# A change to a kernel

A Trainium2 kernel in raw Bass. Each change is traced through the code before it is run; then its result is given, and at the end why.

## The inputs

From the reference program:

~~~python
D_MODEL = 1024
BATCH = 1
SEQ = 256
DEPTH = 1
GRID_W = 64
CTX_LEN = 256
N_MIXERS = 2
CONV_WIDTH = 3
GLA_HEADS = 4
GLA_DK_TOT = D_MODEL // 2
GLA_DV_TOT = D_MODEL
GLA_DK = GLA_DK_TOT // GLA_HEADS
GLA_DV = GLA_DV_TOT // GLA_HEADS
GLA_GATE_RANK = 16
GLA_TAU = 16.0
GLA_CHUNK = 64
D_FF = -(-8 * D_MODEL // (3 * 256)) * 256
N_ADA = 6
EPS = 1e-6
DEPTH_2 = 2
D_FF_2 = 2816
N_NORMS = 6
HEAD_DIM = 64
CONV_CH = 512
CONV_K = 31
SWA_HQ = 8
SWA_HKV = 2
SWA_G = SWA_HQ // SWA_HKV
WINDOW = 128
BLK = 128
FOX_H = 16
AB_IN = 2 * CONV_CH + SWA_HQ * HEAD_DIM + 2 * SWA_HKV * HEAD_DIM
AB_OUT = CONV_CH + SWA_HQ * HEAD_DIM
FOX_IN = 3 * FOX_H * HEAD_DIM + FOX_H
FOX_OUT = FOX_H * HEAD_DIM
NEG = -1e30
_drawn_inputs = setup_inputs
def setup_inputs(seed=0):
    out = dict(first_inputs(seed))
    for name, value in second_inputs(seed + 1).items():
        if name != "x":
            out[name + "_2"] = value
    return out
def setup_inputs(seed=0):
    import zlib
    import numpy as np
    out = dict(_drawn_inputs(seed))
    spreads = {}
    factors = {'norm1_g': 3.016, 'norm2_g': 6.493, 'conv_ln_b_2': 2.976}
    for name, (base, spread) in spreads.items():
        noise = np.random.default_rng([zlib.crc32(name.encode()), seed]).standard_normal(out[name].shape)
        drawn = base * np.exp(spread * noise) if base else spread * noise
        out[name] = __import__('jax').numpy.asarray(drawn.astype(out[name].dtype))
    for name, factor in factors.items():
        out[name] = (out[name] * factor).astype(out[name].dtype)
    return out
~~~

## The kernel

This version passes the check below. Parts that the changes do not touch are left out, as marked.

~~~python
from contextlib import ExitStack
import concourse.bass as bass
from concourse import mybir
ALU = mybir.AluOpType
ACT = mybir.ActivationFunctionType
F32 = mybir.dt.float32
F32R = mybir.dt.float32r
AX_X = mybir.AxisListType.X
P = 128
SEQ = 256
TOKT = SEQ // P
D = 1024
KT = D // P
# ... lines 14 to 17 left out
FF = 2816
FCH = 256
NCH = FF // FCH
FFN_UNITS = 3 * NCH
# ... lines 22 to 30 left out
FOX_H = 16
GRID_W = 64
CONV, FFN0, FFN1, AB, FFN2, FFN3, FOX, FFN4 = range(8)
# ... lines 34 to 54 left out
NORMED = (CONV, FFN0)
# ... lines 56 to 80 left out
def block_program(nc, out, **w):
# ... lines 82 to 103 left out
    with ExitStack() as ctx:
        def sb(name, shape, dt=F32):
            return ctx.enter_context(nc.sbuf_tensor(name, shape, dt))
        def sem(name):
            return ctx.enter_context(nc.semaphore(name))
        ps = ctx.enter_context(nc.psum_tensor("ps", [P, 8, 512], F32))
# ... lines 110 to 114 left out
        xn = sb("xn", [P, TOKT, D])
        xT_pair = sb("xT_pair", [P, 2, KT, SEQ], F32R)
        xT_hi, xT_lo = xT_pair[:, 0, :, :], xT_pair[:, 1, :, :]
        yT_hi = sb("yT_hi", [P, KT, SEQ], F32R)
        yT_lo = sb("yT_lo", [P, KT, SEQ], F32R)
        act_pair = sb("act_pair", [P, 2 * TOKT, FCH])
        sil = act_pair[:, 0:TOKT, :]
        hid = act_pair[:, TOKT:2 * TOKT, :]
        hT_hi = sb("hT_hi", [P, 2, SEQ], F32R)
        hT_lo = sb("hT_lo", [P, 2, SEQ], F32R)
        rows = sb("rows", [P, 4, D])
        ident = sb("ident", [P, P])
# ... lines 127 to 209 left out
        x_landed = [sem(f"x_landed{i}") for i in range(TOKT)]
# ... lines 211 to 241 left out
        ada_row_a = sem("ada_row_a")
# ... lines 243 to 245 left out
        y_tok0 = sem("y_tok0")
# ... lines 247 to 256 left out
        x_mid = sem("x_mid")
        gained = sem("gained")
# ... lines 259 to 265 left out
        xT_hi_ok = sem("xT_hi_ok")
        xT_ok = sem("xT_ok")
        rows_landed = sem("rows_landed")
        out_landed = sem("out_landed")
        up_tok0 = sem("up_tok0")
        sil_done = sem("sil_done")
        hid_done = sem("hid_done")
# ... lines 273 to 278 stand in the diff
        gate_ok = sem("gate_ok")
        sil_wide = sem("sil_wide")
        up_rest_ok = sem("up_rest_ok")
        up_sum = sem("up_sum")
        hid_wide = sem("hid_wide")
        r_ps = sem("r_ps")
# ... lines 285 to 353 left out
        WIDE_BANK = (2, 3, 0, 1)
# ... lines 355 to 367 left out
        def _(sp):
# ... lines 369 to 384 left out
            def load_rows(s):
# ... lines 386 to 390 left out
                sp.dma_start(rows[:, 1, :], post).then_inc(rows_landed, 16)
                if s + 1 in NORMED:
                    sp.dma_start(rows[:, 0, :], norm_row(*PRE_ROW[s + 1])).then_inc(rows_landed, 16)
# ... lines 394 to 456 left out
            sp.dma_start(rows[:, 0, :], w["norm2_g"].to_broadcast([P, D])).then_inc(g2_row_landed, 16)
# ... lines 458 to 511 left out
            for t in range(TOKT):
# ... lines 513 to 516 left out
            sp.wait_ge(out_landed, 16 * 2 * TOKT)
        @block.tensor
        def _(pe):
            def product(o, a_hi, a_lo, b_hi, b_lo, first, last):
                pe.matmul(o, a_hi, b_lo, start=first, stop=False, skip_group_check=True)
                pe.matmul(o, a_hi, b_hi, start=False, stop=False, skip_group_check=True)
                return pe.matmul(o, a_lo, b_hi, start=False, stop=last, skip_group_check=True)
# ... lines 524 to 526 left out
            def tok(t):
                return slice(t * P, (t + 1) * P)
            def turn_x(s, t):
                if s in NORMED:
                    pe.wait_ge(xn_done, xn_count(s, t))
                for h in range(2):
                    if s == FFN1:
                        pe.wait_ge(x_mid, 2 * t + h + 1)
# ... lines 535 to 538 left out
                    for k in range(4):
                        tr = pe.transpose(ps[:, turn_bank(s, t, h), tok(k)], (xn if s in NORMED else x)[:, t, tok(4 * h + k)], ident[:, :])
                    tr.then_inc(xT_ps, 1)
            def keep_warm(count, bank=3):
                for _ in range(count):
                    pe.matmul(ps[:, bank, 0:P], ones[:, :], ones[:, :], start=True, stop=True)
            def fresh_hi(s, n, h, t, bank):
                hi, lo = unit(n)
                pe.wait_ge(xT_hi_ok, 4 * s + 2 * t + h + 1)
                for k in range(4):
                    c = slice(k * 512, (k + 1) * 512)
                    x_k = xT_hi[:, 4 * h + k, tok(t)]
                    pe.matmul(ps[:, bank, :], x_k, lo[:, c], start=h == 0 and k == 0, stop=False, skip_group_check=True)
                    pe.matmul(ps[:, bank, :], x_k, hi[:, c], start=False, stop=False, skip_group_check=True)
            def fresh_lo(s, n, h, t, bank):
                hi, _ = unit(n)
                pe.wait_ge(xT_ok, 4 * s + 2 * t + h + 1)
                for k in range(4):
                    mm = pe.matmul(ps[:, bank, :], xT_lo[:, 4 * h + k, tok(t)], hi[:, k * 512:(k + 1) * 512], start=False,
                                   stop=h == 1 and k == 3, skip_group_check=True)
                return mm
            def first_units(s, banks):
# ... lines 561 to 563 left out
                fresh_hi(s, n, 0, 0, banks[0])
                fresh_lo(s, n, 0, 0, banks[0])
                fresh_hi(s, n + 1, 1, 0, banks[0])
                turn_x(s, 1)
                mm = fresh_lo(s, n + 1, 1, 0, banks[0])
                if s in FFNS:
                    mm.then_inc(up_tok0, 1)
                fresh_hi(s, n, 0, 1, banks[1])
                fresh_lo(s, n, 0, 1, banks[1]).then_inc(w_used, 1)
            def second_unit(s, bank):
                fresh_hi(s, BASE[s] + 1, 1, 1, bank)
                fresh_lo(s, BASE[s] + 1, 1, 1, bank).then_inc(w_used, 1)
            def up_part(n, k0, t, j=0):
                hi, lo = unit(n, j)
                for k in range(4):
                    c = slice(k * 512, (k + 1) * 512)
                    mm = product(ps[:, t, :], xT_hi[:, k0 + k, tok(t)], xT_lo[:, k0 + k, tok(t)], hi[:, c], lo[:, c],
                                 k0 + k == 0, k0 + k == KT - 1)
                return mm
            def turn_hid(bank):
                for f in range(2):
                    for t in range(TOKT):
                        tr = pe.transpose(ps[:, bank, f * SEQ + t * P:f * SEQ + (t + 1) * P], hid[:, t, tok(f)], ident[:, :])
                tr.then_inc(hT_ps, 1)
            def turn_r(s):
                pe.wait_ge(x_rstd, 2 * x_event(s) + 2)
                for t in range(TOKT):
                    c = 2 * x_event(s) + t
                    tr = pe.transpose(ps[:, 5, tok(t)], stat[:, 2, c:c + 1].to_broadcast([P, P]), ident[:, :])
                tr.then_inc(r_ps, 1)
            def wide_part(n, u, blocks, j=0):
                hi, lo = unit(n, j)
                for b in blocks:
                    bank = WIDE_BANK[b]
                    cols = [slice(k * 512 + b * P, k * 512 + (b + 1) * P) for k in range(4)]
                    for k in range(4):
                        pe.matmul(ps[:, bank, 0:SEQ], lo[:, cols[k]], xT_hi[:, 4 * u + k, :], start=u == 0 and k == 0, stop=False,
                                  skip_group_check=True)
                    for k in range(4):
                        mm = pe.matmul(ps[:, bank, :].rearrange("p (s c) -> p s c", s=2), hi[:, cols[k]], xT_pair[:, :, 4 * u + k, :],
                                       start=False, stop=u == 1 and k == 3, skip_group_check=True)
                return mm
            def down_part(n, aT_hi, aT_lo, k0, t, first, last, j=0, ks=(0, 1), quick=False):
                hi, lo = unit(n, j)
                for k in ks:
                    for h in range(2):
                        c = slice(k * D + h * 512, k * D + (h + 1) * 512)
                        mm = product(ps[:, 4 + 2 * t + h, :], aT_hi[:, k0 + k, tok(t)], aT_lo[:, k0 + k, tok(t)],
                                     hi[:, c], lo[:, c], first and k == 0, last and k == 1)
                        if quick and k == 1 and h == 0:
                            mm.then_inc(y_first, 1)
                return mm
            def ffn(s):
# ... lines 617 to 622 left out
                def wide_end(j):
                    wide_part(n, 1, (0, 1), j).then_inc(gate_ps, 1)
                    wide_part(n, 1, (2, 3), j).then_inc(w_used, 1)
                    pe.wait_ge(hT_ok, NCH * f + j)
                    down_part(n + 1, hT_hi, hT_lo, 0, 0, isinstance(j, int), False, j)
                    down_part(n + 1, hT_hi, hT_lo, 0, 1, isinstance(j, int), False, j).then_inc(w_used, 1)
                wide_part(n - 1, 0, (0, 1), 1)
                pe.wait_ge(hid_done, 4 * f + 2)
                wide_part(n - 1, 0, (2, 3), 1).then_inc(w_used, 1)
                turn_hid(4)
                if s in FOLDED:
                    turn_r(s)
                wide_end(1)
                with pe.Fori(2, NCH - 1) as i:
                    pe.wait_ge(gate_sum, v - 1 + i)
                    wide_part(n - 1, 0, (0, 1), i)
                    pe.wait_ge(up_sum, v - 1 + i)
                    wide_part(n - 1, 0, (2, 3), i).then_inc(w_used, 1)
                    wide_end(i)
                last = n + FFN_UNITS - 1
                pe.wait_ge(gate_sum, v + WIDE)
                pe.wait_ge(up_sum, v + WIDE)
                if s == FFN0:
                    pe.wait_ge(ada_p_done, ADA_CH)
                    gate_row(0)
                up_part(last - 3, 0, 0)
                up_part(last - 3, 0, 1).then_inc(w_used, 1)
                up_part(last - 2, 4, 0).then_inc(up_tok0, 1)
                up_part(last - 2, 4, 1).then_inc(w_used, 1)
                if s == FFN0:
                    pe.wait_ge(ada_row_a, 3)
                    gate_row(1)
                pe.wait_ge(hT_ok, NCH * (f + 1) - 1)
                down_part(last - 1, hT_hi, hT_lo, 0, 0, False, False, ks=(0,))
# ... lines 657 to 664 stand in the diff
                    turn_x(s + 1, 0)
                down_part(last, yT_hi, yT_lo, 0, 1, False, True, ks=(1,), quick=(s, 1) in QUICK).then_inc(w_used, 1)
            def channel_ks(i, bank, u, hi, lo, k):
                for c in range(4):
                    w_k = [v[:, k * 512 + c * P:k * 512 + (c + 1) * P] for v in (hi, lo)]
                    mm = product(ps[:, bank + c // 2, (c % 2) * SEQ:(c % 2 + 1) * SEQ], *w_k,
# ... lines 671 to 674 left out
            def channel_unit(i, bank, u):
                hi, lo = unit(BASE[CONV] + i)
                for k in range(4):
                    channel_ks(i, bank, u, hi, lo, k)
# ... lines 679 to 687 left out
            def column_sums(bank, pieces, k0):
                for j in range(2):
                    for h in range(2):
                        g = 2 * j + h
                        mm = pe.matmul(ps[32 * g:32 * g + 32, bank, :], cond32[:, k0 + j, :],
# ... lines 693 to 716 left out
            def token_part(n, second, bank, t):
                hi, lo = unit(n)
                for k in range(4):
                    c = slice(k * 512, (k + 1) * 512)
                    kt = 4 * second + k
                    mm = product(ps[:, bank, :], xT_hi[:, kt, tok(t)], xT_lo[:, kt, tok(t)], hi[:, c], lo[:, c],
                                 kt == 0, kt == KT - 1)
                return mm
            def pair_part(n, h, bank):
                hi, lo = unit(n)
                for k in range(4 * h, 4 * h + 4):
                    for c in range(2):
                        w_k = [v[:, k * 256 + c * P:k * 256 + (c + 1) * P] for v in (hi, lo)]
                        mm = product(ps[:, bank, c * SEQ:(c + 1) * SEQ], *w_k, xT_hi[:, k, :], xT_lo[:, k, :],
# ... lines 731 to 753 left out
            def turn_probs(s, i):
                pe.wait_ge(p_done, first_item[s] + i + 1)
                for g in range(2):
                    for b in range(3):
                        tr = pe.transpose(ps[:, item_bank(i) + g, tok(b)], p_of[s][:, i % 2, g, tok(b)], ident[:, :])
                tr.then_inc(pT_psd, 1)
# ... lines 760 to 771 left out
            pe.transpose(ps[:, 5, 0:KT], cond_rows[:, :], ident[0:KT, 0:KT]).then_inc(c_ps, 1)
            keep_warm(18, bank=7)
            pe.wait_ge(cond32_ok, 1)
            for t in range(TOKT):
                pe.wait_ge(xn_done, t + 1)
                for k in range(KT):
                    tr = pe.transpose(ps[:, k // 2, (k % 2) * SEQ + t * P:(k % 2) * SEQ + (t + 1) * P], xn[:, t, tok(k)], ident[:, :])
                    if t == 1 and k % 2:
                        tr.then_inc(xT_ps, 1)
# ... lines 781 to 786 left out
            pe.transpose(ps[:, 7, 0:P], par_rows[:, 1, :], ident[:, :]).then_inc(par_ps, 1)
# ... lines 788 to 831 left out
            for i, tk in ((0, 0), (0, 1), (1, 0), (1, 1), (2, 0), (3, 0), (2, 1), (3, 1)):
# ... lines 833 to 836 left out
                elif i == 3:
                    mm.then_inc(y_tok0, 1)
# ... lines 839 to 850 left out
            def turn_mix_r(s, bank):
                pe.wait_ge(x_rstd, 2 * x_event(s) + 2)
                for t in range(TOKT):
                    tr = pe.transpose(ps[:, bank, tok(t)], token_factor(s, t).to_broadcast([P, P]), ident[:, :])
                tr.then_inc(mix_r_ps, 1)
# ... lines 856 to 859 left out
            def turn_glu(t):
                pe.wait_ge(evac_v, 5 + t)
                for c in range(CCT):
                    tr = pe.transpose(ps[:, t, tok(c)], sig[:, t, tok(c)], ident[:, :])
                tr.then_inc(glu_ps, 1)
# ... lines 865 to 878 left out
            for t in range(TOKT):
                tr = pe.transpose(ps[:, 3, SEQ + t * P:SEQ + (t + 1) * P], v_chan[:, tok(t)], ident[:, :])
            tr.then_inc(vT_ps, 1)
# ... lines 882 to 912 left out
            for t in range(TOKT):
                for c in range(CCT):
                    tr = pe.transpose(ps[:, 6 + t, tok(c)], acc31[:, c, tok(t)], ident[:, :])
                tr.then_inc(ln_ps, 1)
# ... lines 917 to 924 left out
            for t in range(TOKT):
                for c in range(CCT):
                    tr = pe.transpose(ps[:, 6 + c // 2, (c % 2) * SEQ + t * P:(c % 2) * SEQ + (t + 1) * P],
                                      ln_y[:, t, tok(c)], ident[:, :])
                tr.then_inc(lnT_ps, 1)
# ... lines 930 to 932 left out
            down_part(n + 7, yT_hi, yT_lo, 4, 1, True, False).then_inc(w_used, 1)
            down_part(n + 8, yT_hi, yT_lo, 6, 1, False, False).then_inc(w_used, 1)
            pe.wait_ge(yT_ok, 3)
            down_part(n + 9, yT_hi, yT_lo, 0, 0, False, False)
            down_part(n + 10, yT_hi, yT_lo, 2, 0, False, True).then_inc(y_tok0, 1)
            down_part(n + 9, yT_hi, yT_lo, 0, 1, False, False).then_inc(w_used, 1)
            down_part(n + 10, yT_hi, yT_lo, 2, 1, False, True, ks=(0,))
            turn_x(FFN2, 0)
            down_part(n + 10, yT_hi, yT_lo, 2, 1, False, True, ks=(1,)).then_inc(w_used, 1)
# ... lines 942 to 979 left out
            for t in range(TOKT):
                tr = pe.transpose(ps[:, 0, SEQ + t * FOX_H:SEQ + (t + 1) * FOX_H], cT[0:FOX_H, tok(t)], ident[0:FOX_H, 0:FOX_H])
            tr.then_inc(zf_p, 1)
# ... lines 983 to 994 left out
            def out_part(u, t, ks=(0, 1)):
                pe.wait_ge(oT_ok, 4 + 2 * (u - 12) + ks[-1] + 1)
# ... lines 997 to 1001 left out
                elif u == 15:
                    mm.then_inc(y_tok0, 1)
# ... lines 1004 to 1030 left out
        def _(act):
# ... lines 1032 to 1036 left out
            def split(n, j=0, wait_used=True):
# ... lines 1038 to 1044 left out
                if g is None:
                    act.activation(w_hi[:, slot_of(n), :], raw[:, slot_of(n), :], ACT.Copy).then_inc(hi_ready, 1)
# ... lines 1047 to 1063 left out
            def root_y(b, t):
# ... lines 1065 to 1067 left out
                act.wait_ge(w_used if t else y_tok0, weight_count(y_unit(b)) if t else b + 1)
# ... lines 1069 to 1073 left out
            def quick_root(b, t):
# ... lines 1075 to 1080 left out
                act.wait_ge(w_used if t else y_tok0, weight_count(y_unit(b)) if t else b + 1)
# ... lines 1082 to 1104 left out
            def between(b, func=None):
# ... lines 1106 to 1112 left out
                def summed_square(t):
                    c = 2 * FINAL_EVENT + t
                    act.wait_ge(x_mid, 2 * t + 2)
                    act.activation(tmp[:, t, :], x[:, t, :], ACT.Square, scale=D ** -0.5,
                                   accum_out=stat[:, 0, c:c + 1]).then_inc(x_sq, 1)
                def gained_square(t):
                    c = 2 * x_event(s) + t
                    act.wait_ge(gained, t + 1)
# ... lines 1121 to 1124 left out
                if b == CONV:
                    act.wait_ge(ada_row_a, 2)
# ... lines 1127 to 1164 left out
            def ffn(s):
                f, n = ffn_index(s), BASE[s]
                v = weight_count(n)
                def gates(j):
                    for t in range(TOKT):
# ... lines 1170 to 1176 left out
                def turned(j, bank, dst):
                    act.wait_ge(hT_ps, 2 * f + (2 if j else 1))
                    act.activation(dst, ps[:, bank, :].rearrange("p (f c) -> p f c", f=2), ACT.Copy).then_inc(hT_hi_ok, 1)
                def wide(j):
                    split(n + 2, j)
                    act.wait_ge(gate_ps, WIDE * f + j)
                    act.activation(gate_rest, ps[:, 2:4, SEQ:2 * SEQ], ACT.Copy).then_inc(gate_rest_ok, 1)
# ... lines 1184 to 1189 left out
                    act.activation(up_rest, ps[:, 0:2, SEQ:2 * SEQ], ACT.Copy).then_inc(up_rest_ok, 1)
# ... lines 1191 to 1193 left out
                    act.activation(hT_hi[:, :, :], hid, ACT.Copy).then_inc(hT_hi_ok, 1)
# ... lines 1195 to 1197 left out
                if s == FFN0:
# ... lines 1199 to 1202 left out
                if s in FOLDED:
                    act.wait_ge(r_ps, f)
                    act.activation(r_cols, ps[:, 5, 0:SEQ], ACT.Copy).then_inc(r_ok, 1)
                turned(0, 4, hT_hi[:, :, :])
                with act.Fori(1, NCH - 1) as j:
                    wide(j)
                def gate_row(h):
                    act.wait_ge(ada_ps, 4 + h)
                    act.activation(rows[:, 2, h * 512:(h + 1) * 512], ps[:, 3, :], ACT.Copy).then_inc(ada_row_a, 1)
                if s == FFN0:
                    gate_row(0)
                split(n + FFN_UNITS - 1)
                gates(NCH - 1)
# ... lines 1216 to 1222 stand in the diff
            act.dma_start(par_rows[C_B1:C_B1 + 16, 0, :], w["ada_b"][:, 0:2 * D].rearrange("l (r q) -> (l r) q", q=P)).then_inc(par_landed, 16)
            act.wait_ge(consts, 1)
            warm_up(ACT.Silu)
            act.wait_ge(c_ps, 1)
            act.activation(cond[:, :], ps[:, 5, 0:KT], ACT.Silu).then_inc(cond_ready, 1)
            warm_up(ACT.Sqrt)
# ... lines 1229 to 1238 left out
            for t in range(TOKT):
# ... lines 1240 to 1242 left out
            act.activation(xnT[:, 0:2, :].rearrange("p k c -> p (k c)"), ps[:, 0, :], ACT.Copy).then_inc(xnT_first, 1)
            n = BASE[CONV]
            def half_out(q):
                act.wait_ge(half_ps, q + 1)
                act.activation(half_sum, ps[:, 0 if q else 4, :], ACT.Copy).then_inc(half_sb, 1)
            def split_part(i, a):
# ... lines 1249 to 1252 left out
                act.activation(w_hi[:, slot_of(i), c], raw[:, slot_of(i), c], ACT.Copy).then_inc(hi_ready if a else part_hi, 1)
# ... lines 1254 to 1260 left out
            act.activation(par[:, :], ps[:, 6, 0:N_PAR], ACT.Copy).then_inc(par_ready, 1)
# ... lines 1262 to 1280 left out
            def gate_out(h):
# ... lines 1282 to 1284 left out
                act.activation(gate_c[:, :, :].rearrange("p a b -> p (a b)"),
                               ps[:, 6:8, :].rearrange("p b n -> p (b n)"), ACT.Copy).then_inc(evac_a, 1)
# ... lines 1287 to 1292 left out
            def conv_hi(h):
                act.wait_ge(evac_v, 2 * h + 2)
                act.activation(yT_hi[:, 4 * h:4 * h + 4, :], conv_y[:, :, :], ACT.Copy).then_inc(yT_hi_ok, 1)
# ... lines 1296 to 1313 left out
            act.activation(rows[:, 1, :], ps[:, 0:2, :].rearrange("p b n -> p (b n)"), ACT.Copy).then_inc(ada_row_a, 1)
            act.wait_ge(ada_ps, 3)
            act.activation(mod[:, 0, :], ps[:, 2, 0:KT], ACT.Copy).then_inc(ada_row_a, 1)
# ... lines 1317 to 1328 left out
            def probs_out(s, i):
                act.wait_ge(pT_psd, first_item[s] + i + 1)
                act.activation(pT_of[s][:, i % 2, 0, :], ps[:, item_bank(i), 0:384], ACT.Copy).then_inc(pT_okA, 1)
            def outputs_hi(s, i):
                act.wait_ge(o_ps, first_item[s] + i + 1)
                act.activation(yT_hi[:, out_kt[s] + i, :], ps[:, item_bank(i), 0:SEQ], ACT.Copy).then_inc(oT_hi_ok, 1)
# ... lines 1335 to 1340 left out
            def glu_out(t):
                act.wait_ge(glu_ps, t + 1)
                act.activation(glu_y[:, :, t * P:(t + 1) * P],
                               ps[:, t, :].rearrange("p (c n) -> p c n", c=CCT), ACT.Copy).then_inc(evac_a, 1)
# ... lines 1345 to 1348 left out
            def queries_out(u):
                act.wait_ge(w_used, weight_count(n + u))
                i = 2 * (u - 5)
                act.activation(q_ab[:, i:i + 2, :], ps[:, u - 1, :].rearrange("p (a c) -> p a c", a=2),
                               ACT.Copy).then_inc(evac_a, 1)
# ... lines 1354 to 1361 left out
            act.activation(mix_r, ps[:, 3, 0:SEQ], ACT.Copy).then_inc(mix_r_ok, 1)
# ... lines 1363 to 1368 left out
            act.activation(v_chan, ps[:, 3, 0:SEQ], ACT.Copy).then_inc(v_chan_ok, 1)
# ... lines 1370 to 1408 left out
            act.activation(yT_hi[:, 0:4, :], ab_y, ACT.Copy).then_inc(yT_hi_ok, 1)
# ... lines 1410 to 1419 left out
            act.activation(mix_r, ps[:, 1, 0:SEQ], ACT.Copy).then_inc(mix_r_ok, 1)
# ... lines 1421 to 1440 left out
            def fox_queries_out(u):
                act.wait_ge(w_used, weight_count(n + u))
                i = 2 * ((u - 4) // 2)
                act.activation(q_fox[:, i:i + 2, :],
                               ps[:, 4 + u % 4, :].rearrange("p (a c) -> p a c", a=2), ACT.Copy).then_inc(evac_a, 1)
# ... lines 1446 to 1450 left out
            act.activation(zf[:, 6, :], ps[:, 0, SEQ:SEQ + 2 * FOX_H], ACT.Copy, scale=-1.0).then_inc(zf_a, 1)
# ... lines 1452 to 1477 left out
        def _(dve):
# ... lines 1479 to 1483 left out
            def split(n, j=0):
# ... lines 1485 to 1488 left out
                if g is None:
                    dve.tensor_tensor(w_lo[:, slot_of(n), :], raw[:, slot_of(n), :], w_hi[:, slot_of(n), :].bitcast(F32),
                                      ALU.subtract).then_inc(raw_done, 1)
# ... lines 1492 to 1523 left out
            def quick_residual(b, t):
# ... lines 1525 to 1529 left out
                for h in range(2):
                    if h:
                        dve.wait_ge(y_sq, e + 1)
                    dve.scalar_tensor_tensor(tmp[:, t, h * HALF:(h + 1) * HALF], ps[:, 4 + 2 * t + h, :], 1.0 if b == FOX else 0.5,
                                             rows[:, 1, h * HALF:(h + 1) * HALF], ALU.mult, ALU.mult).then_inc(y_gained, 1)
# ... lines 1535 to 1537 left out
                for h in range(2):
                    dve.wait_ge(y_gained, 2 * q + h + 1)
                    dve.scalar_tensor_tensor(x[:, t, h * HALF:(h + 1) * HALF], tmp[:, t, h * HALF:(h + 1) * HALF], stat[:, 2, c:c + 1],
                                             x[:, t, h * HALF:(h + 1) * HALF], ALU.mult, ALU.add).then_inc(x_new, 1)
            def residual(b, t):
# ... lines 1543 to 1545 left out
                if b == FFN0:
                    dve.wait_ge(ada_row_a, 4)
                if b <= FFN0:
                    dve.wait_ge(w_used if t else y_tok0, weight_count(y_unit(b)) if t else b + 1)
                    dve.tensor_tensor(tmp[:, t, :], output(t), rows[:, 2 if b else 1, :], ALU.mult).then_inc(t_done, 1)
                    scale = 1.0
                else:
                    e = 2 * (b - FFN1) + t
                    r = reciprocal_root(STAT_Y + e, y_std, y_rstd, e + 1)
                    dve.scalar_tensor_tensor(tmp[:, t, :], output(t), r, rows[:, 1, :], ALU.mult, ALU.mult).then_inc(t_done, 1)
                    scale = 1.0 if b in (AB, FOX) else 0.5
                dve.wait_ge(t_done, 2 * b + t + 1 - sum(q < (b, t) for q in QUICK))
                for h in range(2):
                    c = slice(h * 512, (h + 1) * 512)
                    o = dve.scalar_tensor_tensor(x[:, t, c], tmp[:, t, c], scale, x[:, t, c], ALU.mult, ALU.add)
                    o.then_inc(x_mid if b == FFN0 else x_new, 1)
            def joined_roots():
# ... lines 1563 to 1565 left out
                link(dve.tensor_scalar(stat[:, 1, c:c + 2], stat[:, 0, f:f + 2], EPS, EPS * EPS, ALU.mult, ALU.add))
# ... lines 1567 to 1571 left out
            def final_x(t):
                f = 2 * FINAL_EVENT + t
                for h in range(2):
                    c = slice(h * 512, (h + 1) * 512)
                    dve.tensor_scalar(x[:, t, c], xn[:, t, c], stat[:, 2, f:f + 1], None, ALU.mult).then_inc(x_new, 1)
            def norm_x(s, t):
                r = rms_x(x_event(s), t)
                dve.scalar_tensor_tensor(xn[:, t, :], x[:, t, :], r, rows[:, 0, :], ALU.mult, ALU.mult).then_inc(xn_done, 1)
            def turned_lo(s, t):
                for h in range(2):
                    at = xT_lo[:, 4 * h:4 * h + 4, t * P:(t + 1) * P]
                    dve.wait_ge(xT_hi_ok, 4 * s + 2 * t + h + 1)
                    if s == FFN0:
                        for k in range(4 * h, 4 * h + 4):
                            o = dve.scalar_tensor_tensor(xT_lo[:, k, t * P:(t + 1) * P], ps[:, turn_bank(s, t, h), (k % 4) * P:(k % 4 + 1) * P],
                                                         mod[:, 0, k:k + 1], xT_hi[:, k, t * P:(t + 1) * P].bitcast(F32),
                                                         ALU.add, ALU.subtract)
                        o.then_inc(xT_ok, 1)
                        continue
                    if s in MIXERS:
                        g = C_MIX + 8 * MIXERS.index(s) + 4 * h
                        for k in range(4):
                            o = dve.scalar_tensor_tensor(xT_lo[:, 4 * h + k, t * P:(t + 1) * P], ps[:, turn_bank(s, t, h), k * P:(k + 1) * P],
                                                         par[:, g + k:g + k + 1], xT_hi[:, 4 * h + k, t * P:(t + 1) * P].bitcast(F32),
                                                         ALU.mult, ALU.subtract)
                        o.then_inc(xT_ok, 1)
                        continue
                    dve.tensor_tensor(at, ps[:, turn_bank(s, t, h), :].rearrange("p (k c) -> p k c", k=4),
                                      xT_hi[:, 4 * h:4 * h + 4, t * P:(t + 1) * P].bitcast(F32), ALU.subtract).then_inc(xT_ok, 1)
            def between(b):
# ... lines 1602 to 1606 left out
                if b == CONV:
                    norm_x(s, 0)
                    residual(b, 1)
                    turned_lo(s, 0)
                    split_piece(n, (0, 1, 2, 3))
                    norm_x(s, 1)
# ... lines 1613 to 1618 stand in the diff
                    turned_lo(s, 1)
                    split(n + 1)
                    joined_roots()
                elif s in UNSCALED:
                    split_piece(n, (0, 1))
                    turned_lo(s, 0)
# ... lines 1625 to 1631 left out
                if s < 8 and b != FFN0:
                    split(n + 1)
            def gate_weights():
# ... lines 1635 to 1637 left out
                dve.tensor_tensor(zf_lo.rearrange("p k (o h) -> p k o h", o=8), zf_8,
                                  zf_hi.bitcast(F32).rearrange("p k (o h) -> p k o h", o=8), ALU.subtract).then_inc(zf_ok, 1)
            def ffn(s):
                f, n = ffn_index(s), BASE[s]
                def hidden(j):
                    for t in range(TOKT):
                        dve.wait_ge(sil_done, 4 * f + t + (3 if j else 1))
                        dve.tensor_tensor(hid[:, t, :], ps[:, t, FCH:2 * FCH], sil[:, t, :], ALU.mult).then_inc(hid_done, 1)
                def turned(j, bank, dst, hi):
                    dve.wait_ge(hT_hi_ok, NCH * f + 1 + j)
                    dve.tensor_tensor(dst, ps[:, bank, :].rearrange("p (f c) -> p f c", f=2), hi.bitcast(F32),
                                      ALU.subtract).then_inc(hT_ok, 1)
                def wide(j):
                    dve.wait_ge(gate_rest_ok, WIDE * f + j)
                    dve.tensor_tensor(gate_s, ps[:, 2:4, 0:SEQ], gate_rest, ALU.add).then_inc(gate_sum, 1)
                    if s in FOLDED:
                        dve.wait_ge(gate_sum, WIDE * f + j)
                        dve.tensor_tensor(gate_s, gate_s, r_cols.rearrange("p (o c) -> p o c", o=1).to_broadcast([P, 2, SEQ]),
                                          ALU.mult).then_inc(gate_ok, 1)
                    split(n + 2, j)
                    dve.wait_ge(hT_ok, NCH * f + j)
                    dve.wait_ge(up_rest_ok, WIDE * f + j)
                    dve.tensor_tensor(hid, ps[:, 0:2, 0:SEQ], up_rest, ALU.add).then_inc(up_sum, 1)
                    dve.wait_ge(up_sum, WIDE * f + j)
                    dve.wait_ge(sil_wide, WIDE * f + j)
                    dve.tensor_tensor(hid, hid, sil, ALU.mult).then_inc(hid_wide, 1)
                    split(n + 3, j)
                    dve.wait_ge(hT_hi_ok, NCH * f + 1 + j)
                    dve.tensor_tensor(hT_lo[:, :, :], hid, hT_hi[:, :, :].bitcast(F32), ALU.subtract).then_inc(hT_ok, 1)
                    split(n + 4, j)
                if s in FOLDED:
                    c = 2 * x_event(s)
                    dve.scalar_tensor_tensor(stat[:, 0, EPS_Y:EPS_Y + 2], stat[:, 1, c:c + 2], EPS, stat[:, 1, c:c + 2],
                                             ALU.mult, ALU.mult).then_inc(eps_y_ok, 1)
# ... lines 1672 to 1674 left out
                turned(0, 4, hT_lo[:, :, :], hT_hi[:, :, :])
                if s == FFN1:
                    for t in range(TOKT):
                        final_x(t)
                if s == FFN2:
                    gate_weights()
                if s in FOLDED:
                    dve.wait_ge(r_ok, f)
                with dve.Fori(1, NCH - 1) as j:
                    wide(j)
# ... lines 1685 to 1691 stand in the diff
                dve.tensor_scalar(xn[:, t, :], x[:, t, :], rms_x(0, t), None, ALU.mult).then_inc(xn_done, 1)
            def modulation(q):
                dve.wait_ge(mod_ps, q + 1)
                c = slice(2 * q, 2 * q + 2)
                sums = ps[:, 1 if q else 5, 0:4].rearrange("p (s c) -> p s c", s=2)
                dve.tensor_tensor(mod[:, :, c], sums, par[:, C_B1:C_B1 + 16].rearrange("p (s c) -> p s c", s=2)[:, :, c],
                                  ALU.add).then_inc(mod_mid, 1)
                dve.wait_ge(mod_mid, q + 1)
                dve.scalar_tensor_tensor(mod[:, 1, c], mod[:, 1, c], 1.0, par[:, C_G1 + 2 * q:C_G1 + 2 * q + 2],
                                         ALU.add, ALU.mult).then_inc(mod_ok, 1)
                dve.wait_ge(mod_ok, q + 1)
            def modulated_lo(b):
                fresh = soft[:, :, :].rearrange("p a b -> p (a b)").rearrange("p (k c) -> p k c", k=2)
                for i, k in enumerate((2 * b, 2 * b + 1)):
                    o = dve.tensor_scalar(fresh[:, i, :], xnT[:, k, :], mod[:, 1, k:k + 1], mod[:, 0, k:k + 1], ALU.mult, ALU.add)
# ... lines 1707 to 1711 left out
                dve.tensor_tensor(xT_lo[:, 2 * b:2 * b + 2, :], fresh, xT_hi[:, 2 * b:2 * b + 2, :].bitcast(F32),
                                  ALU.subtract).then_inc(xT_ok, 1)
            def split_part(i, a, ks=(0, 1)):
# ... lines 1715 to 1718 left out
                for k in ks:
                    c = slice((2 * a + k) * 512, (2 * a + k + 1) * 512)
                    dve.tensor_tensor(w_lo[:, slot_of(i), c], raw[:, slot_of(i), c], w_hi[:, slot_of(i), c].bitcast(F32),
                                      ALU.subtract).then_inc(raw_done if 2 * a + k == 3 else part_lo, 1)
# ... lines 1723 to 1748 left out
            def u_out(h):
                dve.wait_ge(w_used, weight_count(n + (9 if h else 4)))
                dve.wait_ge(evac_a, h + 1)
                for b in range(2):
                    u = dve.tensor_tensor(u_pad[:, 2 * b:2 * b + 2, :, 1:GRID_W + 1],
                                          ps[:, 2 + b, :].rearrange("p (a r c) -> p a r c", a=2, r=4),
                                          gate_c[:, 2 * b:2 * b + 2, :].rearrange("p a (r c) -> p a r c", r=4), ALU.mult)
                u.then_inc(evac_v, 1)
            def outer_taps(h):
                for i, tp in ((0, 0), (1, 2)):
                    for c in range(CCT):
# ... lines 1760 to 1765 left out
                        dve.scalar_tensor_tensor(o, u_pad[:, c, :, tp:tp + GRID_W], par[:, wt:wt + 1], o, ALU.mult, ALU.add).then_inc(tap, 1)
            def conv_out(h):
# ... lines 1768 to 1771 left out
                dve.tensor_tensor(conv_y.rearrange("p a b -> p (a b)"), ps[:, 4:6, :].rearrange("p b n -> p (b n)"),
                                  conv_acc.rearrange("p a b -> p (a b)"), ALU.mult).then_inc(evac_v, 1)
            def conv_lo(h):
                dve.wait_ge(yT_hi_ok, h + 1)
                dve.tensor_tensor(yT_lo[:, 4 * h:4 * h + 4, :], conv_y, yT_hi[:, 4 * h:4 * h + 4, :].bitcast(F32),
                                  ALU.subtract).then_inc(yT_ok, 1)
# ... lines 1778 to 1805 left out
            dve.scalar_tensor_tensor(rows[:, 0, :], ps[:, 0:2, :].rearrange("p b n -> p (b n)"), 1.0, rows[:, 0, :],
                                     ALU.add, ALU.mult).then_inc(ada_row_v, 1)
# ... lines 1808 to 1821 left out
            dve.wait_ge(ada_row_a, 1)
            between(CONV)
            def scaled(s, i, bias, sink=None):
# ... lines 1825 to 1843 left out
                dve.tensor_scalar(soft[:, 1, c:c + 4], soft[:, 0 if sink is None else 4, c:c + 4], -1.0, None,
                                  ALU.mult).then_inc(m_ok, 1)
# ... lines 1846 to 1863 left out
            def outputs_lo(s, i):
                dve.wait_ge(oT_hi_ok, first_item[s] + i + 1)
                dve.tensor_tensor(yT_lo[:, out_kt[s] + i, :], ps[:, item_bank(i), 0:SEQ],
                                  yT_hi[:, out_kt[s] + i, :].bitcast(F32), ALU.subtract).then_inc(oT_ok, 1)
# ... lines 1868 to 1877 left out
            def glu(t):
                dve.scalar_tensor_tensor(sig[:, t, :], ps[:, 6 + t, :], token_factor(AB, t), sig[:, t, :], ALU.mult, ALU.mult).then_inc(evac_v, 1)
# ... lines 1880 to 1890 left out
            for g in range(SWA_HKV):
                r = slice(g * DH, (g + 1) * DH)
                dve.scalar_tensor_tensor(k_ab[r, g, :], ps[r, 2, 0:SEQ], DH ** -0.5, mix_r[r, :], ALU.mult, ALU.mult).then_inc(evac_k, 1)
# ... lines 1894 to 1923 left out
            for t in range(TOKT):
                dve.tensor_scalar(ln_y[:, t, :], ps[:, 6 + t, :], zf[:, 7, 8 * t:8 * t + 1], zf[:, 7, 8 * t + 3:8 * t + 4],
                                  ALU.subtract, ALU.mult).then_inc(ln_out, 1)
            outputs_lo(AB, 3)
            dve.wait_ge(yT_hi_ok, 3)
            dve.tensor_tensor(yT_lo[:, 0:4, :], ab_y, yT_hi[:, 0:4, :].bitcast(F32), ALU.subtract).then_inc(yT_ok, 1)
# ... lines 1930 to 1939 left out
            dve.tensor_tensor(zf_4[:, 0, :], ps[:, 0, 0:SEQ], mix_r, ALU.mult).then_inc(zf_scaled, 1)
            dve.wait_ge(zf_a, 1)
            dve.scalar_tensor_tensor(zf_4[:, 1, :], zf_4[:, 0, :], -1.0, zf_4[:, 0, :], ALU.mult, ALU.min).then_inc(zf_z, 1)
# ... lines 1943 to 1945 left out
            dve.tensor_tensor_scan(cT[:, :], zf_4[:, 2, :], zf_4[:, 3, :], 0.0, ALU.add, ALU.subtract).then_inc(zf_v, 1)
# ... lines 1947 to 1963 left out
            def keys_out(u):
                dve.wait_ge(w_used, weight_count(n + u))
                i = 2 * ((u - 4) // 2)
                dve.scalar_tensor_tensor(k_fox[:, i:i + 2, :], ps[:, 4 + u % 4, :].rearrange("p (a c) -> p a c", a=2), DH ** -0.5,
                                         mix_r_pair, ALU.mult, ALU.mult).then_inc(evac_k, 1)
# ... lines 1969 to 1986 left out
        def _(pool):
# ... lines 1988 to 2001 left out
            link(pool.tensor_tensor(sel[:, 0:2], ident[:, 0:64:32], ident[:, 64:P:32], ALU.add))
# ... lines 2003 to 2033 left out
            def ada_p_chunk(q):
                pool.wait_ge(ada_p_landed[q % 2], 16 * (q // 2 + 1))
                for i in range(2):
                    k = 2 * (q % ADA_CH) + i
                    a = ada_p_slot(q)[:, i, :]
                    link(pool.tensor_scalar(a, a, cond[:, k:k + 1], None, ALU.mult))
# ... lines 2040 to 2060 left out
            pool.wait_ge(ada_ps, 3)
            pool.wait_ge(xT_ok, 4 * FFN0 + 4)
            ada_p_section(1)
            load_ada_p(ADA_CH)
            load_ada_p(ADA_CH + 1)
            for q in range(ADA_CH, 2 * ADA_CH):
# ... lines 2067 to 2075 stand in the diff
            pool.memset(rep[:, :, :, REP_W - 2:REP_W], 0.0).then_inc(pads, 1)
            dist_i = pT_ab[:, 0, 0, :].bitcast(mybir.dt.int32)
            dist = pT_ab[:, 0, 1, :]
            pool.iota(dist_i[:, 0:P], pattern=[[-1, P]], base=0, channel_multiplier=1)
            link(pool.iota(dist_i[:, P:3 * P], pattern=[[-1, 2 * P]], base=P, channel_multiplier=1))
            link(pool.tensor_copy(dist, dist_i))
            for h in range(SWA_HQ):
                slope = 2.0 ** (-8.0 * (h + 1) / SWA_HQ)
                b0, b1 = alibi[:, h, 0:P], alibi[:, h, P:3 * P]
                link(pool.tensor_scalar(alibi[:, h, :], dist, -slope, None, ALU.mult))
# ... lines 2086 to 2095 left out
            for h in range(2):
                o = pool.tensor_tensor(tap_w[h].rearrange("p m g c -> p (m g) c"),
                                       cw[:, 4 * h:4 * h + 4, :].rearrange("p m (g o) -> p (m g) o", o=1).to_broadcast([P, 4 * CG, 32]),
                                       mask32[:, :].rearrange("p (o c) -> p o c", o=1).to_broadcast([P, 4 * CG, 32]), ALU.mult)
# ... lines 2100 to 2124 left out
~~~

## The check

Each version is built for the chip and then run in the instruction-level simulator with its race detector on. The run must end, and the outputs must be finite and agree with the reference within bounds. A version can fail by a data race, a semaphore race, a deadlock, NaN or inf, wrong values, a read of memory that it has not written, or a refusal by the build. The simulator fills memory that was never written with NaN and refuses most reads of bytes that still belong to an earlier tile.

## Change 1, to the kernel above

~~~diff
--- before.py
+++ after.py
@@ -273,6 +273,8 @@
         hT_ps = sem("hT_ps")
         hT_hi_ok = sem("hT_hi_ok")
         hT_ok = sem("hT_ok")
+        last_hi = sem("last_hi")
+        last_lo = sem("last_lo")
         gate_ps = sem("gate_ps")
         gate_rest_ok = sem("gate_rest_ok")
         gate_sum = sem("gate_sum")
@@ -657,8 +659,10 @@
                 pe.wait_ge(hid_done, 4 * f + 4)
                 turn_hid(2)
                 down_part(last - 1, hT_hi, hT_lo, 0, 0, False, False, ks=(1,))
+                pe.wait_ge(last_lo, f + 1)
+                down_part(last, yT_hi, yT_lo, 0, 0, False, True, ks=(0,))
                 pe.wait_ge(hT_ok, NCH * (f + 1))
-                down_part(last, yT_hi, yT_lo, 0, 0, False, True).then_inc(y_tok0, 1)
+                down_part(last, yT_hi, yT_lo, 0, 0, False, True, ks=(1,)).then_inc(y_tok0, 1)
                 down_part(last - 1, hT_hi, hT_lo, 0, 1, False, False).then_inc(w_used, 1)
                 down_part(last, yT_hi, yT_lo, 0, 1, False, True, ks=(0,))
                 if s + 1 in UNSCALED:
@@ -1216,7 +1220,9 @@
                 if s == FFN0:
                     gate_row(1)
                 warm_up(ACT.Sqrt)
-                turned(NCH - 1, 2, yT_hi[:, 0:2, :])
+                act.wait_ge(hT_ps, 2 * f + 2)
+                act.activation(yT_hi[:, 0, :], ps[:, 2, 0:SEQ], ACT.Copy).then_inc(last_hi, 1)
+                act.activation(yT_hi[:, 1, :], ps[:, 2, SEQ:2 * SEQ], ACT.Copy).then_inc(hT_hi_ok, 1)
                 split(n + FFN_UNITS)
             act.dma_start(cond_rows[:, :], w["c"].rearrange("b (r q) -> (b r) q", q=P)).then_inc(c_landed, 16)
             act.dma_start(par_rows[C_G1:C_G1 + 8, 0, :], w["norm1_g"].rearrange("l (r q) -> (l r) q", q=P)).then_inc(par_landed, 16)
@@ -1613,6 +1619,8 @@
                     turned_lo(s, 1)
                 elif b == FFN0:
                     split_piece(n, (0, 1))
+                    dve.wait_ge(x_mid, 2)
+                    dve.tensor_tensor(xn[:, 0, :], x[:, 0, :], rows[:, 1, :], ALU.mult).then_inc(gained, 1)
                     turned_lo(s, 0)
                     split_piece(n, (2, 3))
                     residual(b, 1)
@@ -1685,7 +1693,10 @@
                 split(n + FFN_UNITS - 1)
                 dve.wait_ge(hT_ok, NCH * f + NCH - 1)
                 hidden(NCH - 1)
-                turned(NCH - 1, 2, yT_lo[:, 0:2, :], yT_hi[:, 0:2, :])
+                dve.wait_ge(last_hi, f + 1)
+                dve.tensor_tensor(yT_lo[:, 0, :], ps[:, 2, 0:SEQ], yT_hi[:, 0, :].bitcast(F32), ALU.subtract).then_inc(last_lo, 1)
+                dve.wait_ge(hT_hi_ok, NCH * (f + 1))
+                dve.tensor_tensor(yT_lo[:, 1, :], ps[:, 2, SEQ:2 * SEQ], yT_hi[:, 1, :].bitcast(F32), ALU.subtract).then_inc(hT_ok, 1)
                 split(n + FFN_UNITS)
             n = BASE[CONV]
             for t in range(TOKT):
@@ -2067,9 +2078,9 @@
                 ada_p_chunk(q)
                 if q + 2 < 2 * ADA_CH:
                     load_ada_p(q + 2)
-            for t in range(TOKT):
-                pool.wait_ge(x_mid, 2 * t + 2)
-                pool.tensor_tensor(xn[:, t, :], x[:, t, :], rows[:, 1, :], ALU.mult).then_inc(gained, 1)
+            pool.wait_ge(x_mid, 4)
+            pool.wait_ge(gained, 1)
+            pool.tensor_tensor(xn[:, 1, :], x[:, 1, :], rows[:, 1, :], ALU.mult).then_inc(gained, 1)
             pool.wait_ge(ada_ps, 5)
             pool.wait_ge(x_rstd, 2 * x_event(FFN1) + 2)
             pool.memset(rep[:, :, :, 0:CONV_K - 1], 0.0)
~~~

### Trace

1. The hunks in order.
 - Semaphores: `last_hi` and `last_lo` are added.
 - TensorE, end of `ffn`: the token-0 half of `down_part(last, ...)` splits into `ks=(0,)` after `last_lo >= f + 1` and `ks=(1,)` after `hT_ok >= NCH * (f + 1)`. It touches PSUM banks 4 and 5 and yT_hi/yT_lo slices 0 and 1.
 - ScalarE, end of `ffn`: `turned(NCH - 1, 2, yT_hi[:, 0:2, :])` becomes two copies out of PSUM bank 2, columns 0:256 (`last_hi`) and 256:512 (`hT_hi_ok`).
 - VectorE, `between(FFN0)`: it now waits `x_mid >= 2`, computes xn[:, 0, :] and increments `gained`.
 - VectorE, end of `ffn`: one subtract becomes two, on bank 2 columns 0:256 (`last_lo`) and 256:512 (`hT_ok`).
 - GpSimd: the loop over t becomes `x_mid >= 4`, `gained >= 1`, then xn[:, 1, :].

2. Counts on the semaphores kept. NCH = 2816/256 = 11. The old ScalarE call raised `hT_hi_ok` once; the second new copy raises it once. The old VectorE wait was `NCH * f + 1 + j` with j = 10, which is 11f + 11; the new wait `NCH * (f + 1)` is the same number. `hT_ok` gets one increment from the second subtract, so later trips keep their bases. For f = 0 the values are 11 and 11; for f = 1, 22 and 22. These close.

3. Counts on the new semaphores. Each ffn raises `last_hi` once on ScalarE and `last_lo` once on VectorE. The waits are f + 1: 1 for the first ffn, 2 for the second. Each has one producer and one waiter. Across ffns, the next `last_hi` follows a later `hT_ps` value, which TensorE raises only after passing its wait on the earlier `last_lo`. No wait can be met by the wrong increment.

4. Does TensorE deadlock? It issues `turn_hid(2)`, then `down_part(last - 1, ..., ks=(1,))`, then waits `last_lo`. ScalarE waits `hT_ps >= 2f + 2`: `turn_hid(4)` and `turn_hid(2)` give two per ffn, both issued before that wait. VectorE waits `last_hi`, which needs only ScalarE's first copy. No circle. The readiness waits inside `unit` are left out, but the same unit is asked for at the same place in the order.

5. Is the accumulation split sound? `down_part` gives `start` as `first and k == 0` and `stop` as `last and k == 1`. With first=False, the ks=(0,) call neither starts nor stops, and the ks=(1,) call stops banks 4 and 5. The product order is unchanged. For k = 0 it reads yT_hi[:, 0] and yT_lo[:, 0]. `last_lo` covers the latter, and since the subtract reads yT_hi[:, 0] after `last_hi`, the former also. Slice 1 is covered by `hT_ok`. The token-1 calls come after both waits.

6. Operands. yT_hi[:, 0, :] is [128, 256] and so is ps[:, 2, 0:SEQ]. The VectorE subtract has one PSUM input and one SBUF input, within the PSUM page's limit of one PSUM tensor. Its output is 4 bytes wide in SBUF. The shapes are legal.

7. Bank 2 in time. ScalarE issues
`act.activation(yT_hi[:, 0, :], ps[:, 2, 0:SEQ], ACT.Copy).then_inc(last_hi, 1)`
`act.activation(yT_hi[:, 1, :], ps[:, 2, SEQ:2 * SEQ], ACT.Copy).then_inc(hT_hi_ok, 1)`
with no wait between. VectorE issues
`dve.wait_ge(last_hi, f + 1)`
`dve.tensor_tensor(yT_lo[:, 0, :], ps[:, 2, 0:SEQ], ...)`.
Bank 2 holds 512 fp32 per partition, so both halves are the same bank on all four quadrants. Does anything keep VectorE's first read away from ScalarE's second? `last_hi` fires when copy one completes, which is when copy two runs. VectorE's wait on `hT_hi_ok` comes only after its first subtract. ScalarE has no wait on `last_lo`. The two reads are unordered.

8. Does a read against a read matter? The Trainium skill's page on PSUM says two engines on one bank and quadrant at once raise PSUM_COLLISION, that ScalarE-read with VectorE-read is included, and that disjoint columns do not help. So the disjoint column halves do not save it. In the old form the single copy finished, then `hT_hi_ok`, then the single subtract: one engine at a time.

9. Is the overlap long enough? Each copy carries 256 elements per partition, about 213 ns at 1.2 GHz plus a fixed part; the fp32 subtract with a PSUM input takes about 267 ns at 0.96 GHz plus its fixed part. Copy two queues directly behind copy one, while VectorE is let in when copy one ends. Unless VectorE is late from `hidden(NCH - 1)`, they overlap. It cannot be late that way: TensorE transposes hid only after `hid_done >= 4f + 4`, so VectorE has finished `hidden` and sits at the wait. Overlap is therefore expected in every ffn.

10. How other printed code treats a bank shared by these engines. `hidden` reads ps[:, t, FCH:2 * FCH] only after `sil_done` for that t; `wide` reads columns 0:SEQ only after `gate_rest_ok` or `up_rest_ok`, ScalarE having taken SEQ:2 * SEQ of the same banks. These are disjoint columns too, and each pair is serialised. The new pair is the one without such an order.

11. The xn move. VectorE writes xn[:, 0, :] after `x_mid >= 2`. `x_mid` is raised only in `residual` for FFN0, two for each t, and `residual(b, 1)` follows later in the same branch, so 2 means t = 0 done. Its call for t = 0 lies in left-out lines, but `turn_x(FFN1, 0)`, which `turned_lo(s, 0)` depends on, needs `x_mid` 1 and 2, so it comes earlier. Earlier readers of xn[:, 0] are FFN0's transposes, which VectorE passed through `xT_hi_ok`.

12. rows[:, 1, :] is loaded by `load_rows` with `rows_landed`; VectorE's wait for that load is not in the printed lines, and neither was GpSimd's. No finding rests on it.

13. `gained`: VectorE makes 1; GpSimd waits `gained >= 1` before raising it to 2. ScalarE's `gained_square(t)` waits t + 1, so 1 can only be VectorE's and 2 means both. `x_mid >= 4` covers x[:, 1, :]. Closed.

14. Weighing. Counts, accumulation, operands and `gained` hold. The fault met first is at the end of the first ffn: ScalarE's copy of bank 2 columns 256:512 against VectorE's subtract from columns 0:256, unordered and expected to overlap. The forecast is a PSUM bank conflict. The remaining doubt is whether the check counts two reads of one bank.

Verdict before the run: it fails with a data race (chance of passing: 29 in 100).

### Result

The version failed with a data race.

~~~text
PsumBankConflict: PSUM bank conflict (core 0): DVE READ(ps) and the earlier Activation READ(ps) both use PSUM bank 2, partitions 0-31, and nothing orders them: the earlier instruction is Activation instruction #171 and engine DVE is only synchronized with Activation instructions through #170.
Prior Instruction I-5344 : ACT Activation out=[dt.float32r@yT_hi_set+256:[[2048, 128], [1, 256]]] in=[dt.float32@ps_set+1280:[[4096, 128], [1, 256]], 0, 1, 0] func=ActivationFunctionType.Copy  update:S[hT_hi_ok]++1
Current Instruction I-6509 : DVE TensorTensor wait:S[last_hi]>=1 out=[dt.float32r@yT_lo_set:[[2048, 128], [1, 256]]] in=[dt.float32@ps_set+1024:[[4096, 128], [1, 256]], dt.float32@yT_hi_set:[[2048, 128], [1, 256]]] op=AluOpType.subtract  update:S[last_lo]++1
~~~

## Trying a fix

Step 7 found this: Activation #171 is the `hT_hi_ok` copy (+1280), while DVE's `last_lo` subtract (+1024) is synchronized only through #170, the `last_hi` copy. Bank 2 must be handed back before #171; ScalarE waiting on `last_lo` does that and keeps both halves.

~~~diff
--- before.py
+++ after.py
@@ -1223,4 +1223,5 @@
                 act.wait_ge(hT_ps, 2 * f + 2)
                 act.activation(yT_hi[:, 0, :], ps[:, 2, 0:SEQ], ACT.Copy).then_inc(last_hi, 1)
+                act.wait_ge(last_lo, f + 1)
                 act.activation(yT_hi[:, 1, :], ps[:, 2, SEQ:2 * SEQ], ACT.Copy).then_inc(hT_hi_ok, 1)
                 split(n + FFN_UNITS)
~~~

Bank 2 now passes from copy to subtract to copy to subtract, each on a completed semaphore. `last_lo` needs only `last_hi`, so no circle arises, and its next increment follows ScalarE's wait through the next `last_hi`. The run stopped before the moved `xn[:, 0, :]` product: its `rows[:, 1, :]` load may be ordered for GpSimd only, by a left-out wait. That is the main remaining risk. Chance of passing: 80 in 100.

The patched version passed the check.

The run confirms the hand-over: with ScalarE's second copy waiting on `last_lo`, the bank conflict is gone and no deadlock follows; the patched version was not run on a chip. The patch cures the fault and keeps both halves and TensorE's early start. It gives up the overlap of that copy with VectorE's first subtract. The forecast's doubt about `rows[:, 1, :]` was a guess at left-out lines; the pass shows no fault there. The `xn` move was not tested alone. Another place to mend is bank choice: with the second half in a free bank, the two reads could overlap. The printed lines do not settle which bank is free there.

## Why change 1 failed

The rule is in the message and in the Trainium skill's PSUM page: engines must be kept apart by bank and quadrant, whatever the columns, and two reads collide too. Before the change a single copy of the whole bank raised `hT_hi_ok`, and the single subtract waited for it.

A chip would be harmed if the reads overlap, as is likely: the page measured ScalarE-read with VectorE-read raising the error and mostly returning wrong data.

The trace in hindsight. Step 7 decided it, and step 8 supplied the rule.

Step 9 holds as well: the last `hid_done` of an ffn comes from the VectorE instruction directly before its wait on `last_hi`, and TensorE transposes `hid` only after that count, so VectorE is at the wait before ScalarE's first copy can start. The message does not need this, since the check asks only for order.

The result settles the doubt in step 14: two reads of one bank count. Step 12 rested on left-out lines for rows[:, 1, :], and step 11 partly did for the t = 0 residual; the patched version keeps both places unchanged, so the simulator accepts them.

To carry over. When one evacuation of a PSUM bank is split so that a second engine starts on the first part, check that the first engine's remaining accesses to that bank and quadrant are ordered against the second engine, even for reads of disjoint columns.
